# State-space and dilated-attention layers with product-key expert feed-forward

A Trainium2 kernel in raw Bass, and a series of changes to it. Each change is traced through the code, then its result is given.

The kernel runs two layers over 256 tokens in two tiles of 128: a state-space layer with a gated unit, then a layer of dilated attention, each followed by a product-key expert lookup. Every engine has its own instruction stream, and counting semaphores order them. The experts of one tile are gathered while the next tile is computed: `g.at(phase, n)` makes an engine take its gather slots, two a turn, up to turn n, and then that turn's other work follows. PSUM holds eight banks: banks 0 and 1 are the pair that `peer_end` adds to `X`, and the rest pass between projections, scores, transposes and attention output. The top-k search of a phase runs in four quarters on the vector engine, and the scalar engine finishes each quarter in `gate_quarter`, raising `idx_ready` for the slots that use it.

## The inputs

The reference program's inputs, by name, type and shape:

~~~text
x: float32 [1, 256, 1024]
norm_mix: float32 [2, 1024]
norm_ffn: float32 [2, 1024]
norm_final: float32 [1024]
s5_lam_re: float32 [1, 64, 64]
s5_lam_im: float32 [1, 64, 64]
s5_log_step: float32 [1, 64]
s5_b_re: float32 [1, 64, 64, 16]
s5_b_im: float32 [1, 64, 64, 16]
s5_c_re: float32 [1, 64, 16, 64]
s5_c_im: float32 [1, 64, 16, 64]
s5_d: float32 [1, 1024]
s5_w_glu: float32 [1, 1024, 2048]
attn_w_qkv: float32 [1, 1024, 9216]
attn_w_o: float32 [1, 1024, 1024]
peer_w_q: float32 [2, 1024, 2048]
peer_sub_keys: float32 [2, 8, 2, 128, 128]
peer_u: float32 [2, 16384, 1024]
peer_v: float32 [2, 16384, 1024]
~~~

## The kernel

This version passes the check below. Parts that the changes do not touch are left out, as marked.

~~~python
from contextlib import ExitStack
import numpy as np
import concourse.bass as bass
from concourse import mybir
F32 = mybir.dt.float32
U32 = mybir.dt.uint32
ALU = mybir.AluOpType
ACT = mybir.ActivationFunctionType
AX = mybir.AxisListType
P = 128
D = 1024
SEQ = 256
NC = SEQ // P
KT = D // P
EPS = 1e-6
GROUPS, STATE, GH = 64, 64, 16
PAIRS = GROUPS // 2
PPT = PAIRS // KT
HEADS, DH = 16, 64
DILATED = ((128, 1), (512, 4), (2048, 16))
NG = len(DILATED)
PH, NKEYS, TOPK = 8, 128, 16
QUARTERS = 4
QH, QHP = PH // QUARTERS, 2 * PH // QUARTERS
QSTEPS = QH * TOPK
HP = 2 * PH
STEPS = PH * TOPK
RING = 8
PAIRS_G = STEPS // 2
QUAD = 4
TG = P // QUAD
QUADS = STEPS // QUAD
QPQ = QUADS // QUARTERS
BLOCK = 512
NH = HEADS // 2
NEG = -3.0e38
MASKED = -8.0e30
TWO_PI = 6.283185
HALF_PI = 1.5707963
ROUND = 12582912.0
# ... lines 41 to 43 left out
C_ID, C_RAMP, C_IOTA, C_COS, C_SIN, C_REP, C_ALL = 0, 128, 256, 272, 400, 528, 656
M_AT = (0, NG * P)
M_ALL = NG * P + NG * 2 * P
A_WORDS = 15872
def item(layer, c, i):
    if layer == 0:
        return i - WQ0 if c == 0 else WT0 + i
    return WT0 + ITEMS0 + ITEMS1 * c + i
def norm_event(layer, c, ffn):
    return 4 * layer + 2 * c + ffn
def build(nc, x, gains, lam, b_in, c_out, d_skip, w_glu, w_qkv, w_o, w_q, keys, experts, consts,
          masks, out):
    ctx = ExitStack()
    with ctx:
        def sb(name, shape, dt=F32):
            return ctx.enter_context(nc.sbuf_tensor(name, shape, dt))
        def sem(name):
            return ctx.enter_context(nc.semaphore(name))
        X = sb("X", [P, NC, D])
        H = sb("H", [P, D])
# ... lines 64 to 76 left out
        S = sb("S", [P, 2, 2, TG])
# ... lines 78 to 87 left out
        ps = ctx.enter_context(nc.psum_tensor("ps", [P, 8, 512], F32))
# ... lines 89 to 92 left out
        own = con[:, C_REP:C_REP + TG]
        def banks(a, b):
            return ps[:, a:b, :].rearrange("p b n -> p (b n)")
        def view(t, at, *shape):
# ... lines 97 to 103 left out
        def spread(ap, axis, shape):
            return ap.unsqueeze(axis).to_broadcast(shape)
        cosT = view(area, 0, PAIRS, P)
        sinT = view(area, 4096, PAIRS, P)
        WB = view(area, 8192, KT, 2, P)
        CW = view(area, 10240, PAIRS, 2, 32)
# ... lines 110 to 113 left out
        MG = [view(area, 12288 + 512 * i, PPT, P) for i in (4, 5)]
        ZR, ZI = [view(hflat, 512 * i, PPT, P) for i in range(2)]
# ... lines 116 to 141 left out
        MS = view(qs, 0, PPT, P)
# ... lines 143 to 146 left out
        QT = view(area, 9216, NG, 4, P)
        RA = view(area, 10752, BLOCK)
        RB = view(area, 11264, BLOCK)
        RR = [view(area, 11776 + BLOCK * i, BLOCK) for i in range(2)]
        SS = [view(area, 10752 + 768 * i, 768) for i in range(2)]
        PT = [view(area, 12288 + 768 * i, 768) for i in range(2)]
        mask = view(area, 13824, 2 * NG * P)
        O = view(area, 14592, D)
        ring = view(ringmem, 0, RING, 2 * D)
        Hodd = view(area, 6144, 2, D)
        def hrep(phase, j):
            return Hodd[:, j, :] if phase % 2 and j < 2 else Hrep[:, j, :]
# ... lines 159 to 249 left out
        class Gather:
            def __init__(self, slot):
                self.slot, self.done = slot, 0
            def at(self, phase, n):
                if phase is None:
                    return
                end = STEPS * phase + 2 * min(n, PAIRS_G)
                while self.done < end:
                    self.slot(self.done)
                    self.done += 1
        def event(ph, i, heads=(0, QH)):
            if ph == 0 and i == 0:
                return heads[1]
            return QUARTERS * ph + i + 2
        FIRST = [(0, 0, (h, h + 1)) for h in range(QH)]
        BANKS0 = (5, 6, 7, 4)
        PARTS0_AT = 4
        ON_POOL = {5: 1, 6: 1}
        ACT_TURNS = 3
        SPREAD_TO = (2, 3, 2, 3, 2, 3, 4, 2)
        SPREAD_BEHIND = (None, None, 0, 1, 2, 3, None, 4)
        TOPK_PARTS = 4
        S5_AT, S5_K = 14, 4
        GLU_AT, NORM1_AT, WQ_AT = 46, 51, 54
        QKV_AT = 6
        PARTS_AT = (1, 2, 3, 4, 5, 6, 8, 9, 11, 12, 15, 16)
        HEADS_AT = 17
        HALF_AT = 21
        WO_AT = 49
        @block.sync
        def _(sp):
            sp.dma_start(small[:, 0:3, :], lam).then_inc(lam_in, 16)
            sp.dma_start(con[:, 0:C_IOTA], consts[:, 0:C_IOTA]).then_inc(ramp_in, 16)
            sp.dma_start(X[:, 0, :], x[0:P, :]).then_inc(x_in[0], 16)
            sp.dma_start(gain[:, :], gains[0:1, :].to_broadcast([P, D])).then_inc(gain_in, 16)
            sp.dma_start(WB.rearrange("p a b c -> p (a b c)"), b_in).then_inc(wb_in, 16)
            sp.dma_start(craw[:, :, :, :], c_out).then_inc(craw_in, 16)
            sp.dma_start(con[:, C_IOTA:C_ALL], consts[:, C_IOTA:C_ALL]).then_inc(con_in, 16)
# ... lines 288 to 305 left out
            def next_gain(e, n):
                sp.wait_ge(normed, e)
                sp.dma_start(gain[:, :], gains[n:n + 1, :].to_broadcast([P, D])).then_inc(gain_in, 16)
            def load_keys(phase, ready, count):
                sp.wait_ge(ready, count)
                sp.dma_start(keysT, keys[phase // NC]).then_inc(keys_in, 16)
# ... lines 312 to 326 left out
            for c in range(NC):
# ... lines 328 to 330 left out
                weights(1, c, 2, 8)
                sp.wait_ge(score_done, event(1 + c, QUARTERS - 1))
                n = NG * P * (c + 1)
                sp.dma_start(mask[:, 0:n], masks[:, M_AT[c]:M_AT[c] + n]).then_inc(mask_in, 16)
                weights(1, c, 8, WO + 1)
                load_keys(2 + c, o_turned, c + 1)
# ... lines 337 to 343 left out
        def _(pe):
# ... lines 345 to 372 left out
            def spread_next(phase, blocks):
                for u in blocks:
                    if SPREAD_TO[u] == 4:
                        pe.wait_ge(best_ready, event(phase, 0))
                    spread_block(phase, u, SPREAD_TO[u], SPREAD_BEHIND[u])
            def phase_end(phase):
# ... lines 379 to 383 left out
                spread_next(phase + 1, (7,))
            def turn(src, event):
                pe.wait_ge(normed, event + 1)
                for k in range(KT):
                    last = pe.transpose(ps[:, 2 + k // 4, (k % 4) * P:(k % 4 + 1) * P],
                                        src[:, k * P:(k + 1) * P], ident)
                last.then_inc(turned, 1)
            def turn_halves(src, event, use):
                for half in range(2):
                    if half == 0:
                        pe.wait_ge(h_half, use + 1)
                    else:
                        pe.wait_ge(normed, event + 1)
                    for k in range(4 * half, 4 * half + 4):
                        last = pe.transpose(ps[:, 2 + half, (k % 4) * P:(k % 4 + 1) * P],
# ... lines 399 to 402 left out
            def project(n, bank, act):
                pe.wait_ge(w_in[n % 2], 16 * (n // 2 + 1))
                for k in range(KT):
                    last = pe.matmul(ps[:, bank, :], act[:, k, :], wt[:, n % 2, k, :], start=(k == 0),
                                     stop=(k == KT - 1))
                last.then_inc(w_used, 1)
            def project_turned(n, bank, second_half=None, parts=(0, 1, 2, 3), done=None, w=None):
                if w is None:
                    pe.wait_ge(w_in[n % 2], 16 * (n // 2 + 1))
# ... lines 412 to 420 left out
            def peer_scores(gphase, layer, c, at_norm, at_wq):
                e, ph = norm_event(layer, c, 1), NC * layer + c
                g.at(gphase, at_norm + 2)
                turn(H, e)
                for i in range(QUARTERS + 1):
                    g.at(gphase, at_wq + i)
                    if i == 0:
                        pe.wait_ge(hT_ready, e + 1)
                    if i < 2:
                        spread_next(ph, (2 * i, 2 * i + 1))
                    if i < QUARTERS:
                        project_turned(item(layer, c, (WQ0, WQ1)[layer] + i), 4 + i)
                    if i == 1:
                        pe.wait_ge(keys_in, 16 * (ph + 1))
                    if i >= 1:
                        pe.wait_ge(q_copied, event(ph, i - 1))
                        for m in range(QHP):
                            hp = QHP * (i - 1) + m
                            last = pe.matmul(ps[:, 3 + i, m * P:(m + 1) * P], qT[:, (i - 1) % 2, m, :],
                                             keysT[:, hp, :], start=True, stop=True,
                                             skip_group_check=True)
                        last.then_inc(score_done, 1)
            def s5_bu(c, k):
                u = KT * c + k
                if k >= 1:
                    pe.wait_ge(bu_used, u)
                if k == KT // 2:
                    pe.wait_ge(hT_ready, norm_event(0, c, 0) + 1)
                for r in range(2):
                    for q in range(PPT):
                        quad = slice(32 * q, 32 * (q + 1))
                        last = pe.matmul(ps[:, 4 + q, r * P:(r + 1) * P], WB[quad, k, r, :],
                                         hT[quad, k, :], start=True, stop=True, skip_group_check=True)
                last.then_inc(bu_ready, 1)
            def open_y():
                pe.transpose(ps[:, 2, 0:P], ident, ident).then_inc(y_open, 1)
# ... lines 457 to 490 left out
            def glu_rest(k):
                return pe.matmul(ps[:, 4, 0:P], gT[:, k, :], wglu[1][:, k, 384:512], start=(k == 0),
                                 stop=(k == KT - 1), skip_group_check=True)
            def first_scores():
# ... lines 495 to 510 left out
                score(2, BANKS0[0], 0, (2, 3))
                pe.wait_ge(best_ready, 1)
                for i in (2, 3):
                    pe.wait_ge(wq_in[i - 2], 16)
# ... lines 515 to 522 left out
            def layer0(gphase, c):
                e = norm_event(0, c, 0)
                if c == 0:
                    turn_halves(H, e, 0)
                    pe.wait_ge(half_copied, 1)
                    pe.wait_ge(wb_in, 16)
                else:
                    turn(H, e)
                    g.at(gphase, S5_AT)
                    pe.wait_ge(hT_ready, e + 1)
                    pe.wait_ge(best_ready, event(0, QUARTERS - 1))
                s5_bu(c, 0)
                open_y()
                for k in range(KT):
                    g.at(gphase, S5_AT + S5_K * (k + 1) - 1)
                    if k + 1 < KT:
                        s5_bu(c, k + 1)
                    if c == 0 and k == KT - 1:
                        pe.wait_ge(bu_used, KT)
                        for n in range(k - 1):
                            glu_rest(n)
                    if c == 0 and k:
                        glu_first(k - 1)
                    if c == 0 and k == KT - 1:
                        glu_rest(k - 1)
                    s5_y(c, k)
                if c == 0:
                    glu_first(KT - 1)
                    first_scores()
                    return
                for i in range(4):
                    g.at(gphase, GLU_AT + i)
                    if i == 0:
                        pe.wait_ge(y_gelu, KT * (c + 1))
                    project(item(0, c, GLU + i), 4 + i, gT)
                peer_scores(gphase, 0, c, NORM1_AT, WQ_AT)
            def attn_turn(n):
                m = 2 * (n // 3) + n % 3
                pe.wait_ge(roped, m + 1)
                if m >= 2:
                    pe.wait_ge(qk_copied, m - 1)
                for j in range(4):
                    last = pe.transpose(ps[:, 4 + m % 2, j * P:(j + 1) * P],
                                        RR[m % 2][:, j * P:(j + 1) * P], ident)
                last.then_inc(qk_turned, 1)
            def attn_s(c, half, h):
                u = HEADS * c + NH * half + h
                rows = slice(DH * (h % 2), DH * (h % 2 + 1))
                if h >= 2 - c:
                    pe.wait_ge(s_masked, u - 1 + c)
                for gr in range(NG):
                    for kb in range(c + 1):
                        at = (1 - c) * 512 * (u % 2) + (gr * (c + 1) + kb) * P
                        kt = K0[rows, gr, 4 * half + h // 2, :] if kb == 0 else K1[rows, gr, h // 2, :]
                        last = pe.matmul(ps[:, 2 + at // 512, at % 512:at % 512 + P],
                                         QT[rows, gr, h // 2, :], kt, start=True, stop=True,
                                         skip_group_check=True)
                last.then_inc(s_done, 1)
            def attn_pt(c, half, h):
                u = HEADS * c + NH * half + h
                pe.wait_ge(p_ready, u + 1)
                if u:
                    pe.wait_ge(pT_copied, u)
                for j in range(NG * (c + 1)):
                    last = pe.transpose(ps[:, 5 + j // 4, (j % 4) * P:(j % 4 + 1) * P],
                                        SS[u % 2][:, j * P:(j + 1) * P], ident)
                last.then_inc(p_turned, 1)
            def attn_pv(c, half, h):
                u = HEADS * c + NH * half + h
                pe.wait_ge(pT_copied, u + 1)
                if h == 0 and u:
                    pe.wait_ge(o_scaled, 2 * c + half)
                n = NG * (c + 1)
                for j in range(n):
                    gr, kb = divmod(j, c + 1)
                    vv = (V0[:, gr, (NH * half + h) * DH:(NH * half + h + 1) * DH] if kb == 0 else
                          V1[:, gr, h * DH:(h + 1) * DH])
                    last = pe.matmul(ps[:, 7, h * DH:(h + 1) * DH], PT[u % 2][:, j * P:(j + 1) * P], vv,
                                     start=(j == 0), stop=(j == n - 1), skip_group_check=True)
                last.then_inc(pv_done, 1)
            def layer1(gphase, c):
                e = norm_event(1, c, 0)
                g.at(gphase, 1)
                pe.wait_ge(hrep_ready, 2 * QUAD * (gphase + 1))
                turn(H, e)
                for half in range(2):
                    base = QKV_AT + HALF_AT * half
                    for j in range(11):
                        g.at(gphase, base + j)
                        n = 9 * (2 * c + half) + j
                        if j < 9:
                            if j == 0 and half == 0:
                                pe.wait_ge(hT_ready, e + 1)
                            if j == 0 and half == 1:
                                pe.wait_ge(s_masked, HEADS * c + NH)
                            if j >= 2 and j % 3 == 1:
                                pe.wait_ge(acc_v, (n - 2) // 3 + 1)
                            elif j >= 2:
                                pe.wait_ge(acc_roped, 2 * ((n - 2) // 3) + (n - 2) % 3 + 1)
                            project(item(1, c, QKV + 9 * half + j), 2 + j % 2, hT)
                        if j == 2 and half == 0:
                            pe.wait_ge(idx_ready, event(c + 1, 1))
                        if j >= 2 and (j - 2) % 3 < 2:
                            attn_turn(n - 2)
                    base = HEADS_AT + HALF_AT * half
                    for i in range(NH + 3):
                        g.at(gphase, base + i)
                        if i == 0:
                            pe.wait_ge(idx_ready, event(c + 1, QUARTERS - 1))
                            pe.wait_ge(qk_copied, 6 * (2 * c + half + 1))
                            pe.wait_ge(acc_roped, 6 * (2 * c + half + 1))
                            pe.wait_ge(acc_v, 3 * (2 * c + half + 1))
                        if 2 <= i < NH + 2:
                            attn_pt(c, half, i - 2)
                        if i >= 3:
                            attn_pv(c, half, i - 3)
                        if i < NH:
                            attn_s(c, half, i)
                g.at(gphase, WO_AT)
                pe.wait_ge(o_scaled, 2 * (c + 1))
                for k in range(KT):
                    last = pe.transpose(ps[:, 2 + k // 4, (k % 4) * P:(k % 4 + 1) * P],
                                        O[:, k * P:(k + 1) * P], ident)
                last.then_inc(o_turned, 1)
                for i in range(2):
                    g.at(gphase, WO_AT + 1 + i)
                    if i == 0:
                        pe.wait_ge(oT_ready, c + 1)
                    project(item(1, c, WO + i), 4 + i, gT)
                peer_scores(gphase, 1, c, WO_AT + 3, WO_AT + 7)
# ... lines 653 to 662 left out
        def _(act):
            steps = [0]
            def link(ins):
                steps[0] += 1
                ins.then_inc(act_step, 1)
                act.wait_ge(act_step, steps[0])
            def slot(s):
# ... lines 670 to 674 left out
                if at % QSTEPS == 1:
                    act.wait_ge(idx_ready, event(phase, at // QSTEPS, (0, 1)))
                if phase == 0 and at == QSTEPS // QH + 1:
                    act.wait_ge(idx_ready, event(0, 0))
                if u >= 2:
                    act.wait_ge(v_pe, u - 1)
# ... lines 681 to 698 left out
            def spread_h():
                for u in range(2 * QUAD):
                    copy_block(0, u, u % 4)
            def copy_next(phase, blocks):
                for u in blocks:
                    copy_block(phase, u, SPREAD_TO[u])
# ... lines 705 to 710 left out
            def root(e):
                act.wait_ge(var_ready, e + 1)
                act.activation(stat[:, 2:3], stat[:, 1:2], ACT.Sqrt).then_inc(root_ready, 1)
            def copy_turn(dst, src_ready, count, done):
                act.wait_ge(src_ready, count)
                act.copy(dst[:, :, :].rearrange("p k t -> p (k t)"), banks(2, 4)).then_inc(done, 1)
            def copy_half(half, event, use):
                if half == 0:
                    act.wait_ge(half_turned, use + 1)
                    act.copy(hT[:, 0:4, :].rearrange("p k t -> p (k t)"), ps[:, 2, :]).then_inc(half_copied, 1)
                else:
                    act.wait_ge(turned, event + 1)
                    act.copy(hT[:, 4:8, :].rearrange("p k t -> p (k t)"), ps[:, 3, :]).then_inc(hT_ready, 1)
            def peer_scores(gphase, layer, c, at_norm, at_wq):
                e, ph = norm_event(layer, c, 1), NC * layer + c
                g.at(gphase, at_norm + 1)
                root(e)
                g.at(gphase, at_norm + 3)
                copy_turn(hT, turned, e + 1, hT_ready)
                for i in range(QUARTERS):
                    g.at(gphase, at_wq + 1 + i)
                    if i < 2:
                        copy_next(ph, (2 * i, 2 * i + 1))
                    act.wait_ge(w_used, item(layer, c, (WQ0, WQ1)[layer] + i) + 1)
                    if i >= 2:
                        act.wait_ge(score_done, event(ph, i - 2))
                    act.copy(qT[:, i % 2].rearrange("p k t -> p (k t)"),
                             ps[:, 4 + i, :]).then_inc(q_copied, 1)
                g.at(gphase, at_wq + 1 + TOPK_PARTS)
                gate_quarter(ph, 0)
            def gate_quarter(ph, i, heads=(0, QH)):
                e = event(ph, i, heads)
                act.wait_ge(best_ready, e)
                act.activation(gex[:, heads[0]:heads[1]], gex[:, heads[0]:heads[1]],
                               ACT.Exp).then_inc(gate_exp, 1)
                width = QPQ // QH * (heads[1] - heads[0])
                n, at = QPQ * i + QPQ // QH * heads[0], TOPK * heads[0]
                act.wait_ge(sel_ready, e)
                for j in range(QUAD):
                    for r in range(QUAD):
                        last = act.copy(lay[TG * r:TG * (r + 1), ph % NC, :, j, n:n + width],
                                        sel[TG * j:TG * (j + 1), :, at + width * r:at + width * (r + 1)])
                    if e == 1:
                        link(last)
                        act.copy(rows[:, 0, j, 0:width],
                                 lay[:, 0, 0, j, 0:width]).then_inc((first_rows, idx_ready)[j == QUAD - 1], 1)
                if e == 1:
                    return
                link(last)
                act.copy(rows[:, ph % NC, :, n:n + width],
                         lay[:, ph % NC, 0, :, n:n + width]).then_inc(idx_ready, 1)
            def other_gates(ph, apart):
                for i in range(1, QUARTERS):
                    g.at(ph, apart * (TOPK_PARTS * i - 1) + 1)
                    gate_quarter(ph, i)
# ... lines 766 to 799 left out
            def base_y(c, k):
                act.activation(ps[:, 2, 0:P], hT[:, k, :], ACT.Copy,
                               scale=skip[:, k:k + 1]).then_inc(y_base, 1)
# ... lines 803 to 814 left out
            def first_layer0():
# ... lines 816 to 848 left out
                def copy_q(i, bank, parts=slice(0, QHP)):
                    act.copy(qT[:, i % 2, parts].rearrange("p k t -> p (k t)"),
                             ps[:, bank, P * parts.start:P * parts.stop]).then_inc(q_copied, 1)
                act.wait_ge(first_q, 1)
                copy_q(0, 4, slice(0, 2))
                act.wait_ge(z0_ready, KT)
                spread_h()
                gate_quarter(*FIRST[0])
# ... lines 857 to 862 left out
                g.at(0, 1)
                act.wait_ge(wq_used, 2)
                copy_q(3, BANKS0[3])
                g.at(0, 3)
                act.wait_ge(w_used, item(0, 0, WQ0 + 1) + 1)
                act.wait_ge(score_done, 4)
                copy_q(1, BANKS0[1])
                g.at(0, PARTS0_AT)
                copy_turn(hT, turned, norm_event(0, 1, 0) + 1, hT_ready)
                g.at(0, PARTS0_AT + 3)
                gate_quarter(0, 1)
                for i in range(2, QUARTERS):
                    g.at(0, PARTS0_AT + TOPK_PARTS * (i - 1) + 3)
                    gate_quarter(0, i)
            def layer0(gphase, c):
                e = norm_event(0, c, 0)
                link(act.activation(MS[:, :, 0:1], ramp[:, 0:PPT].unsqueeze(2), ACT.Copy, scale=0.0))
                spread_step(0)
                g.at(gphase, S5_AT)
                act.wait_ge(hT_ready, e + 1)
                act.wait_ge(y_open, c + 1)
                base_y(c, 0)
                for k in range(KT):
                    g.at(gphase, S5_AT + S5_K * (k + 1))
                    if k + 1 < KT:
                        spread_step(k + 1)
                    gelu_y(c, k)
                g.at(gphase, GLU_AT + 4)
                act.wait_ge(w_used, item(0, c, GLU + 4))
                act.activation(sig, banks(6, 8), ACT.Sigmoid).then_inc(sig_ready, 1)
                peer_scores(gphase, 0, c, NORM1_AT, WQ_AT)
            def exp_p(c, half, h):
                u, n = HEADS * c + NH * half + h, NG * P * (c + 1)
                act.wait_ge(nmx_ready, u + 1)
                act.activation(SS[u % 2][:, 0:n], SS[u % 2][:, 0:n], ACT.Exp, bias=nmx[:, u:u + 1],
                               scale=DH ** -0.5, accum_out=den[:, u:u + 1]).then_inc(p_ready, 1)
            def copy_pt(c, half, h):
                u, n = HEADS * c + NH * half + h, NG * P * (c + 1)
                act.wait_ge(p_turned, u + 1)
                if u >= 2:
                    act.wait_ge(pv_done, u - 1)
                act.copy(PT[u % 2][:, 0:n], banks(5, 7)[:, 0:n]).then_inc(pT_copied, 1)
            def layer1(gphase, c):
                e = norm_event(1, c, 0)
                g.at(gphase, 2)
                copy_turn(hT, turned, e + 1, hT_ready)
                g.at(gphase, 4)
                gate_quarter(c + 1, 1)
                for half in range(2):
                    base = QKV_AT + HALF_AT * half
                    for j in range(9 + 3):
                        g.at(gphase, base + j)
                        if half == 0 and base + j in PARTS_AT[7::4]:
                            gate_quarter(c + 1, PARTS_AT.index(base + j) // TOPK_PARTS + 1)
                        if j >= 1 and j <= 9 and (j - 1) % 3 == 2:
                            act.wait_ge(w_used, item(1, c, QKV + 9 * half + j))
                            gr = (j - 1) // 3
                            dst = V0[:, gr, half * BLOCK:(half + 1) * BLOCK] if c == 0 else V1[:, gr, :]
                            act.copy(dst, ps[:, 2 + (j - 1) % 2, :]).then_inc(acc_v, 1)
                        if j >= 3 and (j - 3) % 3 < 2:
                            gr, k = divmod(j - 3, 3)
                            m = 6 * (2 * c + half) + 2 * gr + k
                            act.wait_ge(qk_turned, m + 1)
                            dst = (QT[:, gr] if k == 0 else
                                   K0[:, gr, 4 * half:4 * half + 4, :] if c == 0 else K1[:, gr])
                            act.copy(dst.rearrange("p m t -> p (m t)"), ps[:, 4 + m % 2, :]).then_inc(qk_copied, 1)
                    base = HEADS_AT + HALF_AT * half
                    for i in range(1, NH + 3):
                        g.at(gphase, base + i)
                        if i - 1 < NH:
                            exp_p(c, half, i - 1)
                        if i >= 3:
                            copy_pt(c, half, i - 3)
                g.at(gphase, WO_AT + 1)
                copy_turn(gT, o_turned, c + 1, oT_ready)
                peer_scores(gphase, 1, c, WO_AT + 3, WO_AT + 7)
            act.wait_ge(lam_in, 16)
            act.activation(step, small[:, 2, :], ACT.Exp).then_inc(lam_act, 1)
            act.wait_ge(lam_dve, 1)
            act.activation(mag, xr, ACT.Exp).then_inc(lam_act, 1)
            act.wait_ge(lam_dve, 2)
            act.activation(sn, frac, ACT.Sin, scale=TWO_PI).then_inc(lam_act, 1)
# ... lines 945 to 963 left out
        def _(pool):
# ... lines 965 to 971 left out
            def link(ins):
                steps[0] += 1
                ins.then_inc(pool_step, 1)
                pool.wait_ge(pool_step, steps[0])
# ... lines 976 to 1008 left out
            def last_state(k):
                q, end = slice(PPT * k, PPT * (k + 1)), slice(P - 1, P)
                pool.tensor_tensor(z0re[:, q].unsqueeze(2), Q1[:, :, end], Q3[:, :, end], ALU.add)
                pool.tensor_tensor(z0im[:, q].unsqueeze(2), Q2[:, :, end], Q4[:, :, end],
                                   ALU.add).then_inc(z0_ready, 1)
            pool.wait_ge(ramp_in, 16)
            pool.wait_ge(lam_dve, 2)
# ... lines 1016 to 1028 left out
            for s in range(2 * NC * STEPS):
# ... lines 1030 to 1033 left out
                if at % QSTEPS == (QUAD - 1 if s < QUAD else 0):
                    pool.wait_ge(idx_ready, event(phase, at // QSTEPS, (0, 1)))
                if phase == 0 and at == QSTEPS // QH:
                    pool.wait_ge(idx_ready, event(0, 0))
                if s in (4, 6):
                    pool.wait_ge(wq_used, s // 2 - 1)
# ... lines 1040 to 1046 left out
        def _(v):
            steps = [0]
            def link(ins):
                steps[0] += 1
                ins.then_inc(dve, 1)
                v.wait_ge(dve, steps[0])
            def slot(s):
# ... lines 1054 to 1057 left out
                if not second:
                    if at % QSTEPS == 0:
                        v.wait_ge(idx_ready, event(phase, at // QSTEPS, (0, 1)))
                    if u >= 2:
                        v.wait_ge(gelu_ready, u - 1)
# ... lines 1063 to 1071 left out
            def peer_end(phase):
# ... lines 1073 to 1076 left out
                v.wait_ge(v_pe, PAIRS_G * (phase + 1))
                v.tensor_tensor(X[:, c, :], X[:, c, :], banks(0, 2), ALU.add).then_inc(peer_done, 1)
            def norm_sum(c):
                link(v.tensor_tensor_reduce(gflat, X[:, c, :], X[:, c, :], 1.0, 0.0, ALU.mult,
                                            ALU.add, stat[:, 0:1]))
                v.tensor_scalar(stat[:, 1:2], stat[:, 0:1], 1.0 / D, EPS, ALU.mult,
                                ALU.add).then_inc(var_ready, 1)
# ... lines 1084 to 1091 left out
            def norm(gphase, start, c, e, done, h_free, count):
                norm_sum(c)
                g.at(gphase, start + 1)
                norm_scale(c, e, done, h_free, count)
# ... lines 1096 to 1144 left out
            def tile_of(t, k):
                return t[:, PPT * k:PPT * (k + 1), :]
            def s5_rotate(c, k):
                u = KT * c + k
                if u:
                    v.wait_ge(prod_ready, u)
                v.wait_ge(bu_ready, u + 1)
                v.wait_ge(tab_act, k + 1)
                co, si = tile_of(cosT, k), tile_of(sinT, k)
                bre, bim = ps[:, 4:8, 0:P], ps[:, 4:8, P:2 * P]
                v.tensor_tensor(T1, co, bre, ALU.mult)
                v.tensor_tensor(T2, si, bim, ALU.mult)
                link(v.tensor_tensor(T3, si, bre, ALU.mult))
                link(v.tensor_tensor(T1, T1, T2, ALU.add))
                v.tensor_tensor(T2, co, bim, ALU.mult).then_inc(bu_used, 1)
                v.wait_ge(bu_used, u + 1)
                link(v.tensor_tensor(T2, T2, T3, ALU.subtract))
                for src, z0 in ((T1, z0re), (T2, z0im)):
                    last = v.tensor_tensor(src[:, :, 0:1], src[:, :, 0:1],
                                           z0[:, PPT * k:PPT * (k + 1)].unsqueeze(2), ALU.add)
                link(last)
            def s5_scan(c, k):
                u = KT * c + k
                zr, zi = T3, T1
                v.wait_ge(ms_ready, k + 1)
                flat = [t.rearrange("p q t -> p (q t)") for t in (MS, T1, T2, zr, zi)]
                link(v.tensor_tensor_scan(flat[3], flat[0], flat[1], 0.0, ALU.mult, ALU.add))
                v.tensor_tensor_scan(flat[4], flat[0], flat[2], 0.0, ALU.mult, ALU.add).then_inc(scanned, 1)
                v.wait_ge(scanned, k + 1)
                co, si = tile_of(cosT, k), tile_of(sinT, k)
                v.wait_ge(y_ready, u)
                v.tensor_tensor(P1, co, zr, ALU.mult)
                v.tensor_tensor(P2, si, zr, ALU.mult)
                v.scalar_tensor_tensor(out=P3, in0=si, scalar=-1.0, in1=zi, op0=ALU.mult, op1=ALU.mult)
                v.tensor_tensor(P4, co, zi, ALU.mult).then_inc(prod_ready, 1)
# ... lines 1180 to 1193 left out
            def first_scan(k):
# ... lines 1195 to 1205 left out
                if k:
                    v.wait_ge(y_ready, k)
                    v.wait_ge(z0_ready, k)
                v.wait_ge(zr_ready, k + 1)
                v.tensor_tensor(Q1, co, ZR, ALU.mult)
# ... lines 1211 to 1218 left out
            def first_layer0():
# ... lines 1220 to 1233 left out
                        link(v.tensor_tensor(sig[:, 896:D], sig[:, 896:D], ps[:, 4, 0:P], ALU.mult))
                    last = v.tensor_tensor(X[:, 0, cols], X[:, 0, cols], sig[:, cols], ALU.add)
                last.then_inc(glu_done, 1)
                v.wait_ge(glu_done, 1)
                norm_halves(0, norm_event(0, 0, 1))
                v.wait_ge(x_in[1], 16)
                norm_sum(1)
                top_k(None, 0, *FIRST[0])
            def layer0(gphase, c):
                for k in range(KT):
                    if k == 0:
                        g.at(gphase, S5_AT + 1)
                        v.wait_ge(z0_ready, KT)
                        v.tensor_tensor(z0re, z0re, mag, ALU.mult)
                        link(v.tensor_tensor(z0im, z0im, mag, ALU.mult))
                        s5_rotate(c, 0)
                    g.at(gphase, S5_AT + S5_K * k + 1)
                    s5_scan(c, k)
                    g.at(gphase, S5_AT + S5_K * (k + 1))
                    if k + 1 < KT:
                        s5_rotate(c, k + 1)
                g.at(gphase, GLU_AT + 5)
                v.wait_ge(sig_ready, 3)
                link(v.tensor_tensor(sig, sig, banks(4, 6), ALU.mult))
                v.tensor_tensor(X[:, c, :], X[:, c, :], sig, ALU.add).then_inc(glu_done, 1)
                v.wait_ge(glu_done, c + 1)
                norm(gphase, NORM1_AT, c, norm_event(0, c, 1), normed, None, 0)
                top_k(gphase, WQ_AT + 2, c, 0)
            def top_k(gphase, start, ph, i, heads=(0, QH)):
                for part in range(TOPK_PARTS):
                    g.at(gphase, start + part)
                    top_k_part(ph, i, part, heads)
            def top_k_part(ph, i, part, heads=(0, QH)):
                (best_of_halves, sum_pairs, best_of_sums, find_experts)[part](ph, i, heads)
            def best_of_halves(ph, i, heads):
                bank = 4 + i if ph else 4 if heads == (0, 1) else BANKS0[i]
                sc = ps[:, bank, :].rearrange("p (a n) -> p a n", a=QHP)
                if ph == 0 and i == 0:
                    v.wait_ge(con_in, 16)
                v.wait_ge(score_done, event(ph, i, heads) if ph or i == 0 else event(0, QUARTERS - 1))
                halves = range(2 * heads[0], 2 * heads[1])
                for m in halves:
# ... lines 1276 to 1280 left out
                link(last)
            def sum_pairs(ph, i, heads):
                halves = range(2 * heads[0], 2 * heads[1])
                for m in halves:
# ... lines 1285 to 1294 left out
                link(v.tensor_tensor(cand.rearrange("p h (i j) -> p h i j", j=TOPK)[:, hs],
                                     spread(pairs[:, hs, 0, :], 3, shape),
                                     spread(pairs[:, hs, 1, :], 2, shape), ALU.add))
            def best_of_sums(ph, i, heads):
                cand2 = S2.rearrange("p (h two) n -> p h (two n)", two=2)
                hs = slice(*heads)
# ... lines 1301 to 1310 left out
                v.tensor_tensor(gex[:, hs], best[:, hs],
                                best[:, hs, 0:1].to_broadcast([P, heads[1] - heads[0], TOPK]),
                                ALU.subtract).then_inc(best_ready, 1)
                for h in range(*heads):
                    last = v.max_index(pos[:, h, 8:16], best[:, h, 8:16], cand2[:, h, :])
                link(last)
            def find_experts(ph, i, heads):
                e, nh = event(ph, i, heads), heads[1] - heads[0]
                ihalves = itopf.rearrange("p (h two) k -> p h two k", two=2)
# ... lines 1320 to 1335 left out
                if e > 1:
                    v.wait_ge(idx_ready, e - 1)
                v.scalar_tensor_tensor(out=sel[:, 0, steps], in0=found[:, 0, steps], scalar=float(NKEYS),
                                       in1=found[:, 1, steps], op0=ALU.mult, op1=ALU.add)
# ... lines 1340 to 1342 left out
                v.tensor_tensor(sel[:, 1, steps].rearrange("p (h k) -> p h k", h=nh), gex[:, hs],
                                spread(grec[:, hs], 2, [P, nh, TOPK]), ALU.mult).then_inc(sel_ready, 1)
            def other_quarters(ph, apart, at=1):
                for i in range(1, QUARTERS):
                    for part in range(TOPK_PARTS):
# ... lines 1348 to 1364 left out
                    v.wait_ge(qk_turned, m - 1)
                lo, hi = slice(0, DH // 2), slice(DH // 2, DH)
                v.tensor_tensor(rr[:, :, lo], ra[:, :, lo], rb[:, :, hi], ALU.subtract)
                v.tensor_tensor(rr[:, :, hi], ra[:, :, hi], rb[:, :, lo], ALU.add).then_inc(roped, 1)
            def attn_mask(c, half, h):
                u, n = HEADS * c + NH * half + h, NG * P * (c + 1)
                v.wait_ge(s_done, u + 1)
                if u >= 2:
                    v.wait_ge(p_turned, u - 1)
                at = (1 - c) * 512 * (u % 2)
                v.tensor_tensor_reduce(SS[u % 2][:, 0:n], banks(2, 4)[:, at:at + n], mask[:, 0:n],
                                       1.0, NEG, ALU.add, ALU.max, mx[:, u:u + 1]).then_inc(s_masked, 1)
                v.wait_ge(s_masked, u + 1)
                v.tensor_scalar(nmx[:, u:u + 1], mx[:, u:u + 1], -(DH ** -0.5), None,
                                ALU.mult).then_inc(nmx_ready, 1)
            def attn_scale(c, half):
                u = HEADS * c + NH * half
                v.wait_ge(pv_done, u + NH)
                v.wait_ge(p_ready, u + NH)
                link(v.reciprocal(rden[:, u:u + NH], den[:, u:u + NH]))
                v.tensor_tensor(O[:, half * BLOCK:(half + 1) * BLOCK].rearrange("p (h e) -> p h e", h=NH),
                                ps[:, 7, :].rearrange("p (h e) -> p h e", h=NH),
                                spread(rden[:, u:u + NH], 2, [P, NH, DH]), ALU.mult).then_inc(o_scaled, 1)
            def layer1(gphase, c):
                norm(gphase, 0, c, norm_event(1, c, 0), normed, h_spread, 2 * QUAD * (2 + c))
                for half in range(2):
                    base = QKV_AT + HALF_AT * half
                    for n in range(1 if half == 0 else base + 1, base + 11):
                        g.at(gphase, n)
                        if half == 0 and n in PARTS_AT:
                            i, part = divmod(PARTS_AT.index(n), TOPK_PARTS)
                            top_k_part(gphase, i + 1, part)
                        j = n - base - 2
                        if 0 <= j < 9 and j % 3 < 2:
                            rope(c, half, j)
                    base = HEADS_AT + HALF_AT * half
                    if half == 0:
                        v.wait_ge(mask_in, 16 * (c + 1))
                    for i in range(1, NH + 1):
                        g.at(gphase, base + i)
                        attn_mask(c, half, i - 1)
                    g.at(gphase, base + (NH + 2) + 1)
                    attn_scale(c, half)
                g.at(gphase, WO_AT + 3)
                v.wait_ge(w_used, item(1, c, WO + 2))
                v.tensor_tensor(X[:, c, :], X[:, c, :], banks(4, 6), ALU.add).then_inc(wo_done, 1)
                v.wait_ge(wo_done, c + 1)
                norm(gphase, WO_AT + 3, c, norm_event(1, c, 1), normed, None, 0)
                top_k(gphase, WO_AT + 9, 2 + c, 0)
# ... lines 1414 to 1435 left out
def _constants():
# ... lines 1437 to 1440 left out
    con[:, C_REP:C_REP + P] = np.tile(np.eye(TG), (QUAD, QUAD))
    inv = np.float32(10000.0) ** (-np.arange(DH // 2, dtype=np.float32) / np.float32(DH // 2))
    ang = np.arange(SEQ, dtype=np.float32)[:, None] * inv.astype(np.float32)[None, :]
    for c in range(NC):
        a = np.tile(ang[c * P:(c + 1) * P], (1, 2))
# ... lines 1446 to 1457 left out
    def by_state(t):
        return t.reshape(PAIRS, 2, STATE).transpose(1, 2, 0).reshape(P, PAIRS)
# ... lines 1460 to 1467 left out
    def by_item(w):
        n = w.shape[1] // BLOCK
        return w.reshape(KT, P, n, BLOCK).transpose(2, 1, 0, 3).reshape(n, P, KT * BLOCK)
# ... lines 1471 to 1487 left out
def kernel(**inputs):
# ... lines 1489 to 1493 left out
    ap = {k: nc.dram_tensor(k, a.shape, mybir.dt.from_np(a.dtype), kind="ExternalInput").ap()
          for k, a in arrays.items()}
    out = nc.dram_tensor("out", (SEQ, D), F32, kind="ExternalOutput").ap()
# ... lines 1497 to 1501 left out
~~~

## The check

Each version is built for the chip and then run in the instruction-level simulator with its race detector on. The run must end, and the outputs must be finite and agree with the reference within bounds. A version can fail by a data race (a PSUM bank conflict among them), a semaphore race, a deadlock, NaN or inf, wrong values, a read of memory that it has not written, or a refusal by the build. The simulator fills memory that was never written with NaN and refuses most reads of bytes that still belong to an earlier tile.

## Change 1, to the kernel above

~~~diff
--- before.py
+++ after.py
@@ -271,11 +271,11 @@
         TOPK_PARTS = 4
         S5_AT, S5_K = 14, 4
         GLU_AT, NORM1_AT, WQ_AT = 46, 51, 54
-        QKV_AT = 6
-        PARTS_AT = (1, 2, 3, 4, 5, 6, 8, 9, 11, 12, 15, 16)
-        HEADS_AT = 17
+        QKV_AT = 3, 24
+        PARTS_AT = (1, 3, 4, 5, 7, 8, 9, 10, 11, 13, 14, 15)
+        HEADS_AT = 14
         HALF_AT = 21
-        WO_AT = 49
+        WO_AT = 46
         @block.sync
         def _(sp):
             sp.dma_start(small[:, 0:3, :], lam).then_inc(lam_in, 16)
@@ -606,7 +606,7 @@
                 pe.wait_ge(hrep_ready, 2 * QUAD * (gphase + 1))
                 turn(H, e)
                 for half in range(2):
-                    base = QKV_AT + HALF_AT * half
+                    base = QKV_AT[half]
                     for j in range(11):
                         g.at(gphase, base + j)
                         n = 9 * (2 * c + half) + j
@@ -621,23 +621,25 @@
                                 pe.wait_ge(acc_roped, 2 * ((n - 2) // 3) + (n - 2) % 3 + 1)
                             project(item(1, c, QKV + 9 * half + j), 2 + j % 2, hT)
                         if j == 2 and half == 0:
-                            pe.wait_ge(idx_ready, event(c + 1, 1))
+                            pe.wait_ge(best_ready, event(c + 1, 1))
                         if j >= 2 and (j - 2) % 3 < 2:
                             attn_turn(n - 2)
                     base = HEADS_AT + HALF_AT * half
                     for i in range(NH + 3):
                         g.at(gphase, base + i)
                         if i == 0:
-                            pe.wait_ge(idx_ready, event(c + 1, QUARTERS - 1))
                             pe.wait_ge(qk_copied, 6 * (2 * c + half + 1))
                             pe.wait_ge(acc_roped, 6 * (2 * c + half + 1))
                             pe.wait_ge(acc_v, 3 * (2 * c + half + 1))
+                            attn_s(c, half, 0)
+                        if i == 2:
+                            pe.wait_ge(best_ready, event(c + 1, QUARTERS - 1))
                         if 2 <= i < NH + 2:
                             attn_pt(c, half, i - 2)
                         if i >= 3:
                             attn_pv(c, half, i - 3)
-                        if i < NH:
-                            attn_s(c, half, i)
+                        if i + 1 < NH:
+                            attn_s(c, half, i + 1)
                 g.at(gphase, WO_AT)
                 pe.wait_ge(o_scaled, 2 * (c + 1))
                 for k in range(KT):
@@ -738,11 +740,13 @@
                              ps[:, 4 + i, :]).then_inc(q_copied, 1)
                 g.at(gphase, at_wq + 1 + TOPK_PARTS)
                 gate_quarter(ph, 0)
-            def gate_quarter(ph, i, heads=(0, QH)):
+            def gate_quarter(ph, i, heads=(0, QH), apart=None):
                 e = event(ph, i, heads)
                 act.wait_ge(best_ready, e)
                 act.activation(gex[:, heads[0]:heads[1]], gex[:, heads[0]:heads[1]],
                                ACT.Exp).then_inc(gate_exp, 1)
+                if apart:
+                    g.at(*apart)
                 width = QPQ // QH * (heads[1] - heads[0])
                 n, at = QPQ * i + QPQ // QH * heads[0], TOPK * heads[0]
                 act.wait_ge(sel_ready, e)
@@ -906,14 +910,13 @@
                 e = norm_event(1, c, 0)
                 g.at(gphase, 2)
                 copy_turn(hT, turned, e + 1, hT_ready)
-                g.at(gphase, 4)
-                gate_quarter(c + 1, 1)
                 for half in range(2):
-                    base = QKV_AT + HALF_AT * half
+                    base = QKV_AT[half]
                     for j in range(9 + 3):
                         g.at(gphase, base + j)
-                        if half == 0 and base + j in PARTS_AT[7::4]:
-                            gate_quarter(c + 1, PARTS_AT.index(base + j) // TOPK_PARTS + 1)
+                        if half == 0 and base + j in PARTS_AT[3::4]:
+                            gate_quarter(c + 1, PARTS_AT.index(base + j) // TOPK_PARTS + 1,
+                                         apart=(gphase, base + j + 1))
                         if j >= 1 and j <= 9 and (j - 1) % 3 == 2:
                             act.wait_ge(w_used, item(1, c, QKV + 9 * half + j))
                             gr = (j - 1) // 3
@@ -927,12 +930,15 @@
                                    K0[:, gr, 4 * half:4 * half + 4, :] if c == 0 else K1[:, gr])
                             act.copy(dst.rearrange("p m t -> p (m t)"), ps[:, 4 + m % 2, :]).then_inc(qk_copied, 1)
                     base = HEADS_AT + HALF_AT * half
+                    if half == 0:
+                        g.at(gphase, PARTS_AT[-1])
+                        gate_quarter(c + 1, QUARTERS - 1, apart=(gphase, PARTS_AT[-1] + 1))
                     for i in range(1, NH + 3):
                         g.at(gphase, base + i)
+                        if i >= 3:
+                            copy_pt(c, half, i - 3)
                         if i - 1 < NH:
                             exp_p(c, half, i - 1)
-                        if i >= 3:
-                            copy_pt(c, half, i - 3)
                 g.at(gphase, WO_AT + 1)
                 copy_turn(gT, o_turned, c + 1, oT_ready)
                 peer_scores(gphase, 1, c, WO_AT + 3, WO_AT + 7)
@@ -1388,8 +1394,8 @@
             def layer1(gphase, c):
                 norm(gphase, 0, c, norm_event(1, c, 0), normed, h_spread, 2 * QUAD * (2 + c))
                 for half in range(2):
-                    base = QKV_AT + HALF_AT * half
-                    for n in range(1 if half == 0 else base + 1, base + 11):
+                    base = QKV_AT[half]
+                    for n in range(1 if half == 0 else base + 1, (PARTS_AT[-1] + 1, base + 11)[half]):
                         g.at(gphase, n)
                         if half == 0 and n in PARTS_AT:
                             i, part = divmod(PARTS_AT.index(n), TOPK_PARTS)
~~~

The change re-times layer 1's projections, top-k parts, heads and output projection, issues attn_s one head ahead, swaps copy_pt and exp_p, splits gate_quarter around gather slots, and replaces two idx_ready waits with best_ready. Two things are to be checked: whether best_ready orders the top-k reads of banks 5 to 7 before attn_turn, attn_pt and attn_pv write them, and whether attn_s's s_masked wait can always be met.

`best_of_halves` views bank `4 + i` as `sc` and ends in `link(last)`, so the vector engine goes on only when those reads are complete. `best_of_sums`, two parts later, adds one to `best_ready`, at turns 4, 9 and 14 of `PARTS_AT`. For c = 0 the tensor engine waits for 7 before the first `attn_turn` (banks 4 and 5), and for 9 before the first `attn_pt` (bank 5) and `attn_pv` (bank 7). For c = 1 the counts are 11 and 13, and `attn_pt` adds bank 6. Each read ends before the write.

`attn_s` issues heads 0 and 1 at turn 0; turn i then ends with head i + 1, after `attn_pt` of i - 2. At c = 1, the tighter case, head i + 1 needs the mask of head i, which needs scores i and, by `v.wait_ge(p_turned, u - 1)`, transpose i - 2. Both are already issued. `attn_pt` of i - 2 needs `exp_p` of i - 2 and `copy_pt` of i - 3, resting on masks and transposes of those heads and on `attn_pv` of i - 5. The last quarter's gate, ahead of the first `exp_p`, takes `best_ready` and `sel_ready` from parts that precede the first mask. No circle closes.

Verdict: it passes the check.

Result: the version passed the check.

## Change 2, on top of change 1

This one passes the check and is taken as given; some later changes start from it.

~~~diff
--- before.py
+++ after.py
@@ -270,6 +270,7 @@
         SPREAD_BEHIND = (None, None, 0, 1, 2, 3, None, 4)
         TOPK_PARTS = 4
         S5_AT, S5_K = 14, 4
+        ROTATE_AT = 16, 18, 22, 26, 30, 34, 38, 42
         GLU_AT, NORM1_AT, WQ_AT = 46, 51, 54
         QKV_AT = 3, 24
         PARTS_AT = (1, 3, 4, 5, 7, 8, 9, 10, 11, 13, 14, 15)
@@ -534,9 +535,10 @@
                 s5_bu(c, 0)
                 open_y()
                 for k in range(KT):
-                    g.at(gphase, S5_AT + S5_K * (k + 1) - 1)
+                    g.at(gphase, ROTATE_AT[k] + 1)
                     if k + 1 < KT:
                         s5_bu(c, k + 1)
+                    g.at(gphase, ROTATE_AT[k] + 2)
                     if c == 0 and k == KT - 1:
                         pe.wait_ge(bu_used, KT)
                         for n in range(k - 1):
@@ -873,11 +875,9 @@
                 copy_q(1, BANKS0[1])
                 g.at(0, PARTS0_AT)
                 copy_turn(hT, turned, norm_event(0, 1, 0) + 1, hT_ready)
-                g.at(0, PARTS0_AT + 3)
-                gate_quarter(0, 1)
-                for i in range(2, QUARTERS):
-                    g.at(0, PARTS0_AT + TOPK_PARTS * (i - 1) + 3)
-                    gate_quarter(0, i)
+                for i in range(1, QUARTERS):
+                    g.at(0, PARTS0_AT + TOPK_PARTS * i - 1)
+                    gate_quarter(0, i, apart=(0, PARTS0_AT + TOPK_PARTS * i))
             def layer0(gphase, c):
                 e = norm_event(0, c, 0)
                 link(act.activation(MS[:, :, 0:1], ramp[:, 0:PPT].unsqueeze(2), ACT.Copy, scale=0.0))
@@ -1246,18 +1246,15 @@
                 norm_sum(1)
                 top_k(None, 0, *FIRST[0])
             def layer0(gphase, c):
+                g.at(gphase, ROTATE_AT[0])
+                v.wait_ge(z0_ready, KT)
+                v.tensor_tensor(z0re, z0re, mag, ALU.mult)
+                link(v.tensor_tensor(z0im, z0im, mag, ALU.mult))
                 for k in range(KT):
-                    if k == 0:
-                        g.at(gphase, S5_AT + 1)
-                        v.wait_ge(z0_ready, KT)
-                        v.tensor_tensor(z0re, z0re, mag, ALU.mult)
-                        link(v.tensor_tensor(z0im, z0im, mag, ALU.mult))
-                        s5_rotate(c, 0)
-                    g.at(gphase, S5_AT + S5_K * k + 1)
+                    g.at(gphase, ROTATE_AT[k])
+                    s5_rotate(c, k)
+                    g.at(gphase, ROTATE_AT[k] + 1)
                     s5_scan(c, k)
-                    g.at(gphase, S5_AT + S5_K * (k + 1))
-                    if k + 1 < KT:
-                        s5_rotate(c, k + 1)
                 g.at(gphase, GLU_AT + 5)
                 v.wait_ge(sig_ready, 3)
                 link(v.tensor_tensor(sig, sig, banks(4, 6), ALU.mult))
~~~

## Change 3, on top of change 1

~~~diff
--- before.py
+++ after.py
@@ -631,15 +631,12 @@
                             pe.wait_ge(qk_copied, 6 * (2 * c + half + 1))
                             pe.wait_ge(acc_roped, 6 * (2 * c + half + 1))
                             pe.wait_ge(acc_v, 3 * (2 * c + half + 1))
-                            attn_s(c, half, 0)
-                        if i == 2:
-                            pe.wait_ge(best_ready, event(c + 1, QUARTERS - 1))
                         if 2 <= i < NH + 2:
                             attn_pt(c, half, i - 2)
                         if i >= 3:
                             attn_pv(c, half, i - 3)
-                        if i + 1 < NH:
-                            attn_s(c, half, i + 1)
+                        if i < NH:
+                            attn_s(c, half, i)
                 g.at(gphase, WO_AT)
                 pe.wait_ge(o_scaled, 2 * (c + 1))
                 for k in range(KT):
~~~

The change issues attn_s for head i at turn i, after attn_pt and attn_pv, and drops the tensor engine's best_ready wait for the last quarter. Two things are to be checked: whether top-k's reads of banks 5 to 7 are still ordered before attn_pt and attn_pv write there, through s_masked, nmx_ready and p_ready, and whether the new order leaves the s_masked, p_ready and pT_copied waits satisfiable.

The vector loop of the first half runs n to `PARTS_AT[-1]`, 15, so `best_of_halves` for quarters 1 to 3 precedes the first `attn_mask`. Each ends in `link(last)`, so its reads of bank 5, 6 or 7 are complete before the next part. The first mask raises `s_masked`, waits for it and raises `nmx_ready`; `exp_p` waits for that and raises `p_ready`; `attn_pt` waits for `p_ready` before it writes bank 5, or 5 and 6 at c = 1. `attn_pv` follows on the same queue and writes bank 7. `attn_turn` keeps its `best_ready` wait for bank 5. The chain replaces the dropped wait.

Turn i on the tensor engine is now `attn_pt` i - 2, `attn_pv` i - 3, `attn_s` i. At c = 1 scores i need mask i - 1, hence scores i - 1 and transpose i - 3, both from turn i - 1. `attn_pt` i - 2 needs `exp_p` i - 2, resting on scores i - 2 and transpose i - 4, and `copy_pt` i - 3, resting on transpose i - 3 and `attn_pv` i - 5. `attn_pv` i - 3 needs that same copy. All this tensor-engine work was issued on an earlier turn, so all three waits are met.

Verdict: it passes the check.

Result: the version passed the check.

## Change 4, on top of change 2

~~~diff
--- before.py
+++ after.py
@@ -640,8 +640,8 @@
                             attn_pt(c, half, i - 2)
                         if i >= 3:
                             attn_pv(c, half, i - 3)
-                        if i + 1 < NH:
-                            attn_s(c, half, i + 1)
+                        if i < NH:
+                            attn_s(c, half, i)
                 g.at(gphase, WO_AT)
                 pe.wait_ge(o_scaled, 2 * (c + 1))
                 for k in range(KT):
~~~

The change makes the attn_s call at the end of each head turn take head i instead of i + 1, keeping the call for head 0 at turn 0. Two things are to be checked: whether s_done reaches u + 1 only once head u's scores are in PSUM, and whether every attn_s write to banks 2 and 3 is ordered against attn_mask's read of the same columns.

Turn 0 calls `attn_s(c, half, 0)` under `if i == 0:`, and the closing `if i < NH:` calls head 0 again, because i is still 0. Each call ends in `last.then_inc(s_done, 1)`, so a half of 8 heads adds 9. At c = 0 the first call brings `s_done` to 1, the repeat to 2 and head 1 to 3. `attn_mask` of head 1 waits for 2, so from head 1 on the count does not vouch for the head it is read for.

The break comes one head earlier. `attn_mask` of head 0 waits for 1, which the first call's third matmul gives, and reads 384 columns of bank 2. The repeat follows directly: `if h >= 2 - c:` is false for h = 0, so its three matmuls write those columns with no wait. The Trainium skill's page "PSUM — Partial Sum Buffer" says that a TensorE write and a VectorE read in one bank and quadrant at the same time collide and corrupt the read, so rewriting equal values is no defence. Head 0's read races with the repeat; head 1's fault lies behind it in vector order.

Verdict: it fails with a data race.

Result: the version failed with a data race.

~~~text
PsumBankConflict: PSUM bank conflict (core 0): DVE READ(ps) and the earlier PE WRITE(ps) both use PSUM bank 2, partitions 0-31, and nothing orders them: the earlier instruction is PE instruction #1216 and engine DVE is only synchronized with PE instructions through #1213. Two engines may not access one 2048-byte PSUM bank within the same 32-partition quadrant at the same time, reads included and whether or not their bytes overlap (here partitions 0-127 on PE and 0-127 on DVE): the bank is one single-ported RAM per partition and the hardware does not arbitrate. On trn2 the NEFF runs to completion and NRT reports TRAINIUM_NC_ERROR_TYPE_PSUM_COLLISION (NRT_EXEC_COMPLETED_WITH_ERR, code 1004), a colliding read can return corrupted data and a colliding Activation or DVE write is mostly dropped; measured for every pairing of a PE write, an Activation read or write and a DVE read or write in one block, clean across quadrants and across banks. Order the two with a semaphore wait, or put them on different banks. (neuron-cc's scheduler fences such pairs, in a pass concourse does not run; Tile serializes the accesses to each PSUM bank.)
[cut]
~~~

## Change 5, on top of change 2

~~~diff
--- before.py
+++ after.py
@@ -272,11 +272,11 @@
         S5_AT, S5_K = 14, 4
         ROTATE_AT = 16, 18, 22, 26, 30, 34, 38, 42
         GLU_AT, NORM1_AT, WQ_AT = 46, 51, 54
-        QKV_AT = 3, 24
+        QKV_AT = 3, 27
         PARTS_AT = (1, 3, 4, 5, 7, 8, 9, 10, 11, 13, 14, 15)
-        HEADS_AT = 14
+        HEADS_AT = 17
         HALF_AT = 21
-        WO_AT = 46
+        WO_AT = 49
         @block.sync
         def _(sp):
             sp.dma_start(small[:, 0:3, :], lam).then_inc(lam_in, 16)
@@ -630,18 +630,16 @@
                     for i in range(NH + 3):
                         g.at(gphase, base + i)
                         if i == 0:
+                            pe.wait_ge(best_ready, event(c + 1, QUARTERS - 1))
                             pe.wait_ge(qk_copied, 6 * (2 * c + half + 1))
                             pe.wait_ge(acc_roped, 6 * (2 * c + half + 1))
                             pe.wait_ge(acc_v, 3 * (2 * c + half + 1))
-                            attn_s(c, half, 0)
-                        if i == 2:
-                            pe.wait_ge(best_ready, event(c + 1, QUARTERS - 1))
                         if 2 <= i < NH + 2:
                             attn_pt(c, half, i - 2)
                         if i >= 3:
                             attn_pv(c, half, i - 3)
-                        if i + 1 < NH:
-                            attn_s(c, half, i + 1)
+                        if i < NH:
+                            attn_s(c, half, i)
                 g.at(gphase, WO_AT)
                 pe.wait_ge(o_scaled, 2 * (c + 1))
                 for k in range(KT):
@@ -935,10 +933,10 @@
                         gate_quarter(c + 1, QUARTERS - 1, apart=(gphase, PARTS_AT[-1] + 1))
                     for i in range(1, NH + 3):
                         g.at(gphase, base + i)
+                        if i - 1 < NH:
+                            exp_p(c, half, i - 1)
                         if i >= 3:
                             copy_pt(c, half, i - 3)
-                        if i - 1 < NH:
-                            exp_p(c, half, i - 1)
                 g.at(gphase, WO_AT + 1)
                 copy_turn(gT, o_turned, c + 1, oT_ready)
                 peer_scores(gphase, 1, c, WO_AT + 3, WO_AT + 7)
~~~

The change moves layer 1's heads, second-half projections and output projection three turns later, issues attn_s at its own turn, puts exp_p before copy_pt, and waits for the last quarter's best_ready at turn 0. Two things are to be checked: whether exp_p ahead of copy_pt forms no cycle with attn_pt, attn_pv and attn_s, and whether the moved g.at points leave every best_ready, gate_exp and sel_ready wait satisfiable.

Scalar turn i issues `exp_p` i - 1, then `copy_pt` i - 3; tensor turn i issues `attn_pt` i - 2, `attn_pv` i - 3, `attn_s` i. `exp_p` i - 1 needs mask i - 1, hence scores i - 1 and transpose i - 3, both from tensor turn i - 1. That turn needs `exp_p` i - 3 and `copy_pt` i - 4, from scalar turns i - 2 and i - 1, and at c = 1 mask i - 2, resting on tensor turn i - 2. `copy_pt` i - 3 needs transpose i - 3 and `attn_pv` i - 5. Every need points backwards.

`PARTS_AT` raises `best_ready` at turns 4, 9 and 14 and `sel_ready` at 5, 10 and 15, while the first mask stands at 18. The tensor engine's wait at turn 17, for 9 or 13, therefore hangs on no mask. The scalar engine raises `gate_exp` before it takes slots to turns 6, 11 and 16, which end at slot 31; its slots first ask for quarter 1's `idx_ready` at 33. Its turn 18 needs 16 pairs of `v_pe`, and the tensor engine has taken 17. The second projections start at 27, where the first heads end, and finish at 37, before heads at 38. All these waits are met.

Verdict: it passes the check.

Result: the version passed the check.

## Change 6, on top of change 2

~~~diff
--- before.py
+++ after.py
@@ -570,11 +570,11 @@
             def attn_s(c, half, h):
                 u = HEADS * c + NH * half + h
                 rows = slice(DH * (h % 2), DH * (h % 2 + 1))
-                if h >= 2 - c:
-                    pe.wait_ge(s_masked, u - 1 + c)
+                if h >= 2:
+                    pe.wait_ge(s_masked, u - 1)
                 for gr in range(NG):
                     for kb in range(c + 1):
-                        at = (1 - c) * 512 * (u % 2) + (gr * (c + 1) + kb) * P
+                        at = (512, 768)[c] * (u % 2) + (gr * (c + 1) + kb) * P
                         kt = K0[rows, gr, 4 * half + h // 2, :] if kb == 0 else K1[rows, gr, h // 2, :]
                         last = pe.matmul(ps[:, 2 + at // 512, at % 512:at % 512 + P],
                                          QT[rows, gr, h // 2, :], kt, start=True, stop=True,
@@ -634,14 +634,14 @@
                             pe.wait_ge(acc_roped, 6 * (2 * c + half + 1))
                             pe.wait_ge(acc_v, 3 * (2 * c + half + 1))
                             attn_s(c, half, 0)
+                        if i + 1 < NH:
+                            attn_s(c, half, i + 1)
                         if i == 2:
                             pe.wait_ge(best_ready, event(c + 1, QUARTERS - 1))
                         if 2 <= i < NH + 2:
                             attn_pt(c, half, i - 2)
                         if i >= 3:
                             attn_pv(c, half, i - 3)
-                        if i + 1 < NH:
-                            attn_s(c, half, i + 1)
                 g.at(gphase, WO_AT)
                 pe.wait_ge(o_scaled, 2 * (c + 1))
                 for k in range(KT):
@@ -1374,8 +1374,8 @@
                 v.wait_ge(s_done, u + 1)
                 if u >= 2:
                     v.wait_ge(p_turned, u - 1)
-                at = (1 - c) * 512 * (u % 2)
-                v.tensor_tensor_reduce(SS[u % 2][:, 0:n], banks(2, 4)[:, at:at + n], mask[:, 0:n],
+                at = (512, 768)[c] * (u % 2)
+                v.tensor_tensor_reduce(SS[u % 2][:, 0:n], banks(2, 5)[:, at:at + n], mask[:, 0:n],
                                        1.0, NEG, ALU.add, ALU.max, mx[:, u:u + 1]).then_inc(s_masked, 1)
                 v.wait_ge(s_masked, u + 1)
                 v.tensor_scalar(nmx[:, u:u + 1], mx[:, u:u + 1], -(DH ** -0.5), None,
~~~

The change gives c = 1 two 768-word score buffers across banks 2 to 4, relaxes attn_s's s_masked wait to match, and issues attn_s before attn_pt and attn_pv. Two things are to be checked: whether attn_s's writes to banks 3 and 4 are safe against attn_mask's reads and attn_turn's use of bank 4, and whether its s_masked wait never depends on an attn_pt issued after it.

At c = 1 the offset `(512, 768)[c] * (u % 2)` gives head 0 bank 2 and columns 0 to 255 of bank 3; head 1 starts at 768, column 256 of bank 3, and ends in bank 4. Bank 4 is clear of `attn_turn`: turn 0 waits for `qk_copied`, and half 1's projections wait for all 8 masks. Bank 3 is shared by neighbouring heads.

`rows` puts head 0 on partitions 0 to 63 and head 1 on 64 to 127, two row tiles. Turn 0 issues both back to back, and `if h >= 2:` gives head 1 no wait. The Trainium skill's page "PSUM — Partial Sum Buffer" says different row tiles may not write one bank at once and that software must order them. Head 0's last matmul and head 1's first therefore race in bank 3. Head 0's `attn_mask` reading bank 3 under head 1's writes is a second fault, met later because it waits for that last matmul's `s_done`.

The `s_masked` wait can be met: scores i + 1 need mask i - 1, hence transpose i - 3, issued one turn earlier. The race decides.

Verdict: it fails with a data race.

Result: the version failed with a data race.

~~~text
PsumBankConflict: PSUM bank conflict (core 0): PE WRITE(ps) and the earlier PE WRITE(ps) both use PSUM bank 3, partitions 0-31, and nothing orders them: the earlier instruction is PE instruction #2000 and engine PE is only synchronized with PE instructions through #1986. PSUM collision: two Tensor Engine matmuls from different row tiles (stationary operands at SBUF partitions 0 and 64, tiling mode 64x128) write the same PSUM bank quadrant (partitions 0-127 and 0-127) without ordering. The PE array runs different row tiles of one tiling mode concurrently; on trn2 this is NRT error 1004 (PSUM_COLLISION) at 4 or more fp32 columns per matmul and silently wrong sums at 1-2 columns. Order the two with a semaphore wait, or put them on different banks. (neuron-cc's scheduler fences such pairs, in a pass concourse does not run; Tile serializes the accesses to each PSUM bank.)
[cut]
~~~
